# A change to a kernel

A Trainium2 kernel in Tile. Each change is traced through the code before it is run; then its result is given, and at the end why.

## The inputs

From the reference program:

~~~python
D_MODEL = 1024
BATCH = 1
SEQ = 128
DEPTH = 2
DEC_BATCH = 1
DEC_SEQ = 256
PAST_LEN = 128
GRID_W = 64
HEAD_DIM = 64
HY_CH = 256
NA_HEADS = 6
GQA_Q_HEADS = 6
GQA_KV_HEADS = 2
MIX_WIDTH = HY_CH + NA_HEADS * HEAD_DIM + GQA_Q_HEADS * HEAD_DIM
IN_WIDTH = 3 * HY_CH + 3 * NA_HEADS * HEAD_DIM + (GQA_Q_HEADS + 2 * GQA_KV_HEADS) * HEAD_DIM
D_FF = 2816
N_ADA = 9
SHORT_CONV = 3
HY_BANDS = 16
HY_EMB = 1 + 2 * HY_BANDS
HY_FILT_W = 64
HY_DECAY_TARGET = 1e-2
HY_FAST_PCT = 0.3
HY_SLOW_PCT = 1.5
NA_ROWS = 8
NA_COLS = 16
NA_QCOLS = 16
NA_KCOLS = 32
GQA_WINDOW = 128
BLK = 128
ROPE_BASE = 10000.0
EPS = 1e-6
NEG_INF = -1e30
kernel_name = "hymba_style_hyena_natten_swa_diffusion_step"
~~~

The reference program's inputs, by name, type and shape:

~~~text
x_prompt: float32 [1, 128, 1024]
x_sample: float32 [1, 256, 1024]
cache_na_k: float32 [1, 2, 128, 6, 64]
cache_na_v: float32 [1, 2, 128, 6, 64]
cache_gqa_k: float32 [1, 2, 128, 2, 64]
cache_gqa_v: float32 [1, 2, 128, 2, 64]
c: float32 [1, 1024]
c_ctx: float32 [1024]
ada_w: float32 [2, 1024, 9216]
ada_b: float32 [2, 9216]
norm_g: float32 [2, 3, 1024]
ffn_w1: float32 [2, 2, 1024, 2816]
ffn_w3: float32 [2, 2, 1024, 2816]
ffn_w2: float32 [2, 2, 2816, 1024]
w_in: float32 [2, 1024, 2560]
w_out: float32 [2, 1024, 1024]
hy_conv_w: float32 [2, 3, 768]
hy_conv_b: float32 [2, 768]
hy_filt_w1: float32 [2, 33, 64]
hy_filt_b1: float32 [2, 64]
hy_filt_w2: float32 [2, 64, 64]
hy_filt_b2: float32 [2, 64]
hy_filt_w3: float32 [2, 64, 512]
hy_freq: float32 [2, 2, 64]
hy_skip: float32 [2, 256]
na_q_g: float32 [2, 64]
na_k_g: float32 [2, 64]
na_rpb: float32 [2, 6, 15, 31]
gqa_q_g: float32 [2, 64]
gqa_k_g: float32 [2, 64]
gqa_sink: float32 [2, 6]
~~~

## The kernel

This version passes the check below. Parts that the changes do not touch are left out, as marked.

~~~python
import math
import numpy as np
import concourse.bass as bass
from concourse import mybir
F32 = mybir.dt.float32
F32R = mybir.dt.float32r
I32 = mybir.dt.int32
BF16 = mybir.dt.bfloat16
AF = mybir.ActivationFunctionType
ALU = mybir.AluOpType
P = 128
D = 1024
KD = D // P
NCTX = 128
NLAT = 256
NT = NCTX + NLAT
DEPTH = 2
D_FF = 2816
MF = D_FF // P
MG = 3
W2CUT = ((0, 8), (8, 15), (15, 22))
NRAW = 4
NTP = 50
# ... lines 24 to 38 stand in the diff
LATE0 = 1
PAIRD = True
LDEL = 2
HDVE = (1, 3, 5, 7)
NADA = 9
HD = 64
NH = 6
HY = 256
# ... lines 47 to 54 left out
for _name, _w in (
    ("ada_b", DEPTH * NADA * KD), ("norm_g", DEPTH * 3 * KD), ("conv_w", DEPTH * 3 * 6), ("conv_b", DEPTH * 6),
    ("skip", DEPTH * 2), ("naq", DEPTH), ("nak", DEPTH), ("fb", 2), ("freq", 2), ("fscale", 3), ("sel", 4),
# ... lines 58 to 68 left out
def _build(ctx, tc, nc, A):
    cst = ctx.enter_context(tc.tile_pool(name="cst", bufs=1))
    rawp = ctx.enter_context(tc.tile_pool(name="rawp", bufs=NRAW))
    hip = ctx.enter_context(tc.tile_pool(name="hip", bufs=NSPL))
    lop = ctx.enter_context(tc.tile_pool(name="lop", bufs=NSPL))
    adap = ctx.enter_context(tc.tile_pool(name="adap", bufs=NADAB))
    tp = ctx.enter_context(tc.tile_pool(name="tp", bufs=NTP))
    ptp = ctx.enter_context(tc.tile_pool(name="ptp", bufs=1))
    smp = ctx.enter_context(tc.tile_pool(name="smp", bufs=16))
    psp = ctx.enter_context(tc.tile_pool(name="psp", bufs=4, space=bass.MemoryType.PSUM))
    ctx.enter_context(tc.manual_schedule())
    V, S, T = nc.vector, nc.scalar, nc.tensor
    def tt(name, dt=F32, w=388):
        return tp.tile([P, w], dt, tag="t", name=name)
    def ps(name, tag="b"):
        return psp.tile([P, 512], F32, tag=tag, name=name)
    def sm(name, w=64, dt=F32):
        t = smp.tile([P, 64], dt, tag="s", name=name)
        return t[:, :w]
    def load(src, dst):
        nc.sync.dma_start(out=dst, in_=src)
        return dst
    side = load
    def order2(nk, n, flip):
        if flip:
            return [(k, i) for i in range(n) for k in range(nk)]
        return [(k, i) for k in range(nk) for i in range(n)]
    xT = [cst.tile([P, NT], F32, name=f"xT{j}") for j in range(KD)]
    cb = cst.tile([P, 2, D], F32, name="cb")
    ct = cb[:, 0, :KD * 32].rearrange("p (k o) -> p k o", o=32)
    sml = cst.tile([P, NSM], F32, name="sml")
    ident = cst.tile([P, P], F32, name="ident")
    kft = [None, cst.tile([P, 6, HY], F32, name="kft1")]
    def small(name, i, n=1):
        o = SM[name][0] + i
        return sml[:, o:o + n]
    mod = [cst.tile([P, NADA, KD, 2], F32, name=f"mod{l}") for l in range(DEPTH)]
    gsc = [cst.tile([P, 3, KD, 2], F32, name=f"gsc{l}") for l in range(DEPTH)]
    gb0 = cst.tile([P, KD], F32, name="gb0")
    junk = cst.tile([P, D], BF16, name="junk")
    mh = [cst.tile([P, 386], F32R, name=f"mh{k}") for k in range(KD)]
    ml = [cst.tile([P, 386], F32R, name=f"ml{k}") for k in range(KD)]
    accq = cst.tile([P, NT], F32, name="accq")
    ones = cst.tile([P, P], F32, name="ones")
    V.memset(ones, 1.0)
    def split(src, hi, lo):
        S.activation(hi, src, AF.Copy)
        V.tensor_tensor(lo, src, hi.bitcast(F32), op=ALU.subtract)
    jobs = []
    for l in range(DEPTH):
        for f in range(2):
            jobs += [(A["w13a"][l, f, k], 2 * MG * P) for k in range(KD)]
            jobs += [(A["w13"][l, f, m, q], KD * P) for m in range(MF - MG) for q in range(2)]
            for j in range(KD):
                jobs += [(A["w2"][l, f, j, :, a * P:b * P], (b - a) * P) for a, b in W2CUT]
            if f == 0:
                for g in (0, 1, 2, 3, 6, 5, 4):
                    if g == 6:
# ... lines 127 to 134 stand in the diff
    def issue(upto):
        while state["dma"] < min(upto, len(jobs)):
            src, n = jobs[state["dma"]]
            raw = rawp.tile([P, 1024], F32, tag="raw", name="raw")
            load(src, raw[:, :n])
            raws[state["dma"]] = raw
            state["dma"] += 1
    def ahead(upto=None):
        lim = state["cur"] + AHEAD if upto is None else upto
        while state["split"] < min(lim, len(jobs)):
            c = state["split"]
            issue(c + 1)
            raw, n = raws.pop(c), jobs[c][1]
            hi = hip.tile([P, 1024], F32R, tag="hi", name="whi")
            lo = lop.tile([P, 1024], F32R, tag="lo", name="wlo")
            split(raw[:, :n], hi[:, :n], lo[:, :n])
            splits[c] = hi, lo
            state["split"] += 1
            issue(c + NRAW)
    def get():
        b = state["cur"]
        ahead(b + 1)
        state["cur"] += 1
        return splits.pop(b)
    adaq = []
    def ada_load():
        if pend:
            u = pend.pop()
            w = adap.tile([P, D], F32, tag="ada", name="adaw")
            load(A["ada"][u], w)
            adaq.append((u, w))
    def ada_half(l, p, j, v, w):
        i, kind = divmod(p, 3)
        if kind == 1:
            dst, scale = gsc[l][:, i, j, v:v + 1], small("norm_g", (l * 3 + i) * KD + j)
        else:
            dst, scale = mod[l][:, p, j, v:v + 1], 0.5 if p in (2, 8) else 1.0
        V.tensor_tensor_reduce(
            out=junk, in0=w, in1=cb[:, v, :], scale=scale, scalar=small("ada_b", (l * NADA + p) * KD + j),
            op0=ALU.mult, op1=ALU.add, accum_out=dst,
        )
    def ada_tables(l):
        for p in (2, 8):
            t = small("ada_b", (l * NADA + p) * KD, KD)
# ... lines 179 to 188 left out
        V.tensor_tensor(t, t, g.to_broadcast([P, n, 2]), op=ALU.add)
# ... lines 190 to 208 left out
    def ada_tick(rate):
        credit[0] += 2 * rate
        while credit[0] >= 1.0:
            credit[0] -= 1.0
            ada_next()
    def need(l, p, j):
        while (l, p, j) not in done:
            ada_next()
    firsts = {}
    def chunk_load(c):
        a, b = CHUNK[c]
        n = (b - a) * P
        firsts[c] = [[tt("adw", w=NT) for _ in range(2)] for _ in range(KD)]
        for k in range(KD):
            for q in range(2):
                load(A["ada0"][q, k, :, a * P:b * P], firsts[c][k][q][:, :n])
    adm = {}
    def chunk_rows(c):
# ... lines 227 to 233 left out
        rows = tt("adr", w=NT)
        S.activation(rows[:, :n], pm[:, :n], AF.Copy)
        adm[c] = pm, rows
    def chunk_cols(c):
        a, b = CHUNK[c]
        n = b - a
        pm, rows = adm.pop(c)
# ... lines 241 to 250 left out
        done.update((0, p, j) for p in range(2) for j in range(a, b))
    def mm3(out, a, b, start, stop):
        (ah, al), (bh, bl) = a, b
        T.matmul(out, ah, bh, start=start, stop=False)
        T.matmul(out, ah, bl, start=False, stop=False)
        T.matmul(out, al, bh, start=False, stop=stop)
# ... lines 257 to 260 left out
        V.tensor_scalar(a, ss, inv, EPS, op0=ALU.mult, op1=ALU.add)
        V.tensor_scalar(r.bitcast(I32), a.bitcast(I32), 1, None, op0=ALU.logical_shift_right)
        G.tensor_scalar(r.bitcast(I32), r.bitcast(I32), -1.0, float(0x5F3759DF), op0=ALU.mult, op1=ALU.add)
        for _ in range(3):
# ... lines 265 to 269 left out
    def square_chunk(j):
        acc = accq
        sq = acc if j == 0 else tt("sq", w=NT)
        S.activation(sq, xT[j], AF.Square)
        if j:
            V.tensor_tensor(acc, acc, sq, op=ALU.add)
# ... lines 276 to 292 left out
    def stats2(r, dg=None):
        dg = spread_r(r) if dg is None else dg
        pr = ps("pr")
        T.matmul(pr[:, :NT], ones, dg, start=True, stop=True)
        R = tt("R", w=NT)
# ... lines 298 to 305 left out
    def explicit(l, i, R, ks):
        hs = [tt("h", w=NT) for _ in ks]
# ... lines 308 to 320 left out
    def update(l, p, j, py):
        need(l, p, j)
        for v, a, b in SEG:
            V.scalar_tensor_tensor(
                xT[j][:, a:b], py[:, a:b], mod[l][:, p, j, v:v + 1], xT[j][:, a:b], op0=ALU.mult, op1=ALU.add
            )
    def ffn(l, f, first, after):
# ... lines 328 to 337 left out
        PP = [ps(f"up{n}", "ab"[n % 2]) for n in range(2 * MG)]
        hk = []
        for k in range(KD):
            if first and k:
                first(k)
            hi, lo = get()
# ... lines 344 to 357 left out
            elif k == STAT[f][1]:
                R = stats2(rs)
# ... lines 360 to 387 left out
        for m in range(MG, MF):
            PQ = [ps(f"up{q}", "ab"[q]) for q in range(2)]
# ... lines 390 to 392 left out
            if m == MG:
                W = [get(), get()]
                for k in range(KD):
# ... lines 396 to 398 left out
                    if not first and 8 + k in HPLAN[f]:
                        hk += explicit(l, i, R, HPLAN[f][8 + k])
                    if PAIRD and k == LATE0:
                        late(0, PP[0], PP[1])
                ahead()
                if PAIRD or first:
                    late(m, *PQ)
                    continue
            else:
                for q in range(2):
                    W = get()
                    for k in range(KD):
                        up(q, W, k)
                    ahead()
                    if q == 0:
                        ada_tick(rate[0])
            t1 = tt("t1", w=NT)
            S.activation(t1, PQ[0][:, :NT], AF.Silu)
            V.tensor_tensor(t1, PQ[1][:, :NT], t1, op=ALU.mult)
            finish(m, t1)
            if m > MG:
                ada_tick(rate[0])
# ... lines 421 to 424 left out
        for j in range(KD):
            py = ps("dn", "a")
            for a, b in W2CUT:
                hi, lo = get()
                for k in range(a, b):
                    s = slice((k - a) * P, (k - a + 1) * P)
                    mm3(py[:, :NT], (hi[:, s], lo[:, s]), G[k], k == 0, k == MF - 1)
                if b < MF or j < DLATE:
                    ahead()
                    if b < MF and j < KD - 1:
                        ada_tick(rate[1])
            update(l, 2 if f == 0 else 8, j, py)
            after(j)
# ... lines 438 to 446 stand in the diff
        V.tensor_scalar(kq, arg, 1.0 / (2.0 * math.pi), MAGIC, op0=ALU.mult, op1=ALU.add)
        V.tensor_scalar(kq, kq, MAGIC, None, op0=ALU.subtract)
        c1 = 6.28125
        c2 = float(np.float32(0.0019350051879882812))
        c3 = 2.0 * math.pi - c1 - c2
# ... lines 452 to 458 stand in the diff
            self.feats = load(A["feats"], tt("feats", w=NT)[:33])
            load(A["sml"], sml)
            self.fw2 = load(A["fw2"], tt("fw2", w=HD))
        def load_b(self):
            self.w3 = [load(A["fw3"][:, i * HY:(i + 1) * HY], tt("w3", w=HY)) for i in range(2)]
        def load_c(self):
# ... lines 465 to 494 stand in the diff
            pt = [ps("taps") for _ in range(DEPTH)]
            rows = [slice(l * HD, (l + 1) * HD) for l in range(DEPTH)]
            c = slice(t * P, (t + 1) * P)
            for i in range(2):
                for l in range(DEPTH):
# ... lines 500 to 547 stand in the diff
        def work(budget):
            for g in list(bg):
                if budget <= 0:
                    return
                try:
                    budget -= next(g)
                except StopIteration:
                    bg.remove(g)
        def drain(g):
            while g in bg:
                try:
                    next(g)
                except StopIteration:
                    bg.remove(g)
        X = {}
        def loads():
            X["dft"] = dft = [tt(f"dft{i}", w=384 if i == 0 else HY) for i in range(7)]
            side(A["dft0"], dft[0])
            for i in range(6):
                side(A["dft1"][:, i], dft[1 + i])
        def loads2():
            X["nakg"] = side(A["rows"][l, :, 518:], tt("nakg", w=NT))
# ... lines 570 to 574 left out
        def loads3():
            X["gqg0"] = side(A["rows"][l, :, :384], tt("gqg0", w=NT))
            X["gqg1"] = side(A["rows"][l, :, 384:518], tt("gqg1", w=P + 6))
# ... lines 578 to 583 left out
        nq8 = sm("nq8", 1)
        V.tensor_scalar(nq8, small("naq", l), 0.125, None, op0=ALU.mult)
        uc, tm = {}, {}
        def conv(n):
# ... lines 588 to 590 left out
            for v, a, e in SEG:
                S.activation(
# ... lines 593 to 595 left out
            w3 = [small("conv_w", (l * 3 + q) * 6 + n) for q in range(3)]
            V.tensor_scalar(o[:, 1:386], up[:, 0:385], w3[0], small("conv_b", l * 6 + n), op0=ALU.mult, op1=ALU.add)
            for q in (1, 2):
                V.scalar_tensor_tensor(o[:, 1:386], up[:, q:q + 385], w3[q], o[:, 1:386], op0=ALU.mult, op1=ALU.add)
# ... lines 600 to 602 left out
        for grp in range(2):
            for i in range(3):
                pu[grp * 3 + i] = ps(f"hy{i}", "ab"[grp])
            for kb in range(4):
                hi, lo = get()
                for kk, i in order2(2, 3, kb == 3):
                    k = kb * 2 + kk
                    s = slice(kk * 384 + i * P, kk * 384 + (i + 1) * P)
                    mm3(pu[grp * 3 + i][:, :386], (hi[:, s], lo[:, s]), (mh[k], ml[k]), k == 0, k == KD - 1)
                ahead()
                if (grp, kb) == (0, HYS[0]):
                    rs = stats1()
                if (grp, kb) == (0, 3):
                    dg = spread_r(rs)
                ada_tick(MIXRATE[l][grp])
                if (grp, kb) == (1, HYS[1]):
                    R = stats2(rs, dg)
                if grp == 1 and kb > HYS[1]:
                    n = KD // (3 - HYS[1]) if HYS[1] != 0 else 3
                    c = kb - HYS[1] - 1
                    hn = explicit(l, 1, R, range(n * c, min(n * c + n, KD)))
                    settle(hk)
                    hk = hn
                    tm[c] = deferred(pu[c], R, "hyt")
        Y = [[None, None] for _ in range(KD)]
        def emit_y(t, src):
            Y[t] = [tt(f"yh{t}", F32R, NT), tt(f"yl{t}", F32R, NT)]
            split(src, *Y[t])
        def conv_bg():
            settle(hk)
            yield 1.0
            for n in [n for n in range(6) if n not in tm]:
                tm[n] = deferred(pu[n], R, "hyt")
                yield 0.55
            for n in range(6):
                conv(n)
                yield 1.2
# ... lines 640 to 665 stand in the diff
            nh = n // HD
            ss = sm("ss", 3 * nh)
            for t in range(3):
                q2 = tt("q2", w=NT)
                S.activation(q2[:, :n], pts[t][:, lo:lo + n], AF.Square)
                V.tensor_reduce(
                    ss[:, t * nh:(t + 1) * nh], heads(q2[:, :n]), axis=mybir.AxisListType.X, op=ALU.add
                )
            return rsqrt(ss, 3 * nh, 1.0 / HD)
        def scaled(dst, src, r, t, n):
            nh = n // HD
            V.tensor_tensor(
                heads(dst), heads(src),
                r[:, t * nh:(t + 1) * nh].rearrange("p (h o) -> p h o", o=1).to_broadcast([P, nh, HD]), op=ALU.mult,
            )
        def turn(srcs, i, name):
            pt = ps(name)
            for t in range(3):
                T.transpose(pt[:, t * P:(t + 1) * P], srcs[t][:, i * P:(i + 1) * P], ident)
            return pt
        def na_post(pts, isk):
# ... lines 687 to 695 left out
            for i in range(3):
                pt = turn(pts, i, "qkt")
                if isk:
                    S.activation(X["kTN0"][:, i * P:(i + 1) * P], pt[:, :P], AF.Copy, scale=small("nak", l))
                    S.activation(X["kTN"][i][:, P:], pt[:, P:NT], AF.Copy, scale=small("nak", l))
                else:
                    S.activation(X["qTN"][i], pt[:, :NT], AF.Copy, scale=nq8)
            if isk:
                kg = tt("kg", w=NT)
# ... lines 705 to 711 stand in the diff
            K1, K2 = kft[l][:, 0:3], kft[l][:, 3:6]
# ... lines 713 to 719 stand in the diff
                S.activation(zT[t], pz[:, :HY], AF.Copy)
# ... lines 721 to 727 stand in the diff
                else:
                    f = slice((ft - 1) * P, ft * P)
                    for n, mat in enumerate((Cl, Sl)):
                        for t in range(2):
                            T.matmul(
                                pre[:, n * HY:(n + 1) * HY], mat[t][:, f], zT[1 + t], start=(t == 0), stop=(t == 1)
                            )
                zr, zi = pre[:, :HY], pre[:, HY:]
                a, b, c, d = tt("ya", w=HY), tt("yb", w=HY), tt("yc", w=HY), tt("yd", w=HY)
                V.tensor_tensor(a, zr, K1[:, ft], op=ALU.mult)
                V.tensor_tensor(b, zi, K2[:, ft], op=ALU.mult)
                V.tensor_tensor(c, zi, K1[:, ft], op=ALU.mult)
                V.tensor_tensor(d, zr, K2[:, ft], op=ALU.mult)
                if ft < 2:
                    V.tensor_tensor(c[0:1], zi[0:1], K2[0:1, ft], op=ALU.mult)
                    V.memset(b[0:1], 0.0)
                    V.memset(d[0:1], 0.0)
                V.tensor_tensor(a, a, b, op=ALU.add)
                V.tensor_tensor(c, c, d, op=ALU.subtract)
                Yf.append((a, c))
                yield 2.0
# ... lines 749 to 755 stand in the diff
                    T.matmul(pc[:, P:NT], Yf[1 + f][0][:, cs], Cl[f], start=(f == 0), stop=False)
                    T.matmul(pc[:, P:NT], Yf[1 + f][1][:, cs], SiL[f], start=False, stop=(f == 1))
                y = tt("yhy", w=NT)
                for v, a, b in SEG:
                    zz = slice(1 + v + a, 1 + v + b)
                    V.scalar_tensor_tensor(
                        y[:, a:b], z[c][:, zz], small("skip", l * 2 + c), pc[:, a:b], op0=ALU.mult, op1=ALU.add
                    )
# ... lines 764 to 771 stand in the diff
        def hyena():
            yield from conv_bg()
# ... lines 774 to 783 stand in the diff
            pass
        def unit(kind, i, qi):
            u = Unit()
            u.kind, u.i, u.qi, u.n = kind, i, qi, 2 - qi
            return u
        def un_bias(u):
# ... lines 790 to 792 left out
                u.mask = [X["gmask"][u.qi]] * 2
        def un_norm(u):
            nm, n = u.nm, u.n
            sums, rec = nm[:, 4:4 + 2 * n], nm[:, 12:12 + 2 * n]
            if u.kind == "G":
                V.tensor_tensor(sums, sums, nm[:, 8:8 + 2 * n], op=ALU.add)
# ... lines 799 to 805 stand in the diff
                q, k0, k1 = X["qTN"][i], X["kTN0"][:, i * P:(i + 1) * P], X["kTN"][i]
            else:
                q, k0, k1 = X["qTG"][i], X["kTG0"], X["kTG"]
            u.sc = [ps("sc0"), ps("sc1")]
            o = [slice(e * HD, (e + 1) * HD) for e in range(2)]
            qs = slice((1 + u.qi) * P, (2 + u.qi) * P)
            for e in range(2):
                T.matmul(u.sc[e][:, :NT], q[o[e], qs], k1[o[e]], start=True, stop=True)
            if n == 2:
                for e in range(2):
                    T.matmul(u.sc[e][:, NT:512], q[o[e], 0:P], k0[o[e]], start=True, stop=True)
            nm = u.nm = sm("nm", 16)
            pr2 = tt("pr2", w=2 * P) if n == 2 else None
            u.pr = [[(tt("pr0", w=NT), NT)] for e in range(2)]
            if n == 2:
                for e in range(2):
                    u.pr[e].append((pr2[:, e * P:(e + 1) * P], P))
            for e in range(2):
                V.tensor_tensor_reduce(
                    out=u.pr[e][0][0], in0=u.sc[e][:, :NT], in1=u.mask[e], scale=-1.0, scalar=3.0e38, op0=ALU.add,
                    op1=ALU.min, accum_out=nm[:, e * n:e * n + 1],
                )
                if n == 2:
                    V.tensor_reduce(
                        nm[:, 2 * e + 1:2 * e + 2], u.sc[e][:, NT:512], axis=mybir.AxisListType.X, op=ALU.max,
# ... lines 831 to 835 left out
        def un_exp(u):
            nm, n = u.nm, u.n
            if n == 2:
                for e in range(2):
                    S.activation(
                        u.pr[e][1][0], u.sc[e][:, NT:512], AF.Exp, bias=nm[:, 2 * e + 1:2 * e + 2],
                        accum_out=nm[:, 5 + 2 * e:6 + 2 * e],
                    )
            for e in range(2):
                pr = u.pr[e][0][0]
                S.activation(
                    pr, pr, AF.Exp, scale=-1.0, bias=nm[:, e * n:e * n + 1], accum_out=nm[:, 4 + e * n:5 + e * n]
                )
            if u.kind == "G":
                S.activation(nm[:, 8:8 + 2 * n], nm[:, 8:8 + 2 * n], AF.Exp)
        pts2 = {}
        def un_turn(u):
            if u.qi == 0:
# ... lines 854 to 860 stand in the diff
                    T.transpose(pp[:, NT:512], u.pr[e][1][0], ident)
                w = NT if u.qi else 512
                o = e * 896 + u.qi * 512
                S.activation(PT[:, o:o + w], pp[:, :w], AF.Copy)
        def un_pv(u):
            i = u.i
            PT = pts2.pop((u.kind, i))
            py = ps("py", "a")
            vs = []
# ... lines 870 to 875 stand in the diff
                    vs.append(
                        [X["vG"][:, c], X["vcG"][:, c]]
                        + [X["vG"][:, t * P + e * HD:t * P + (e + 1) * HD] for t in (1, 2)]
                    )
            for e in range(2):
                T.matmul(py[e * HD:(e + 1) * HD, :P], vs[e][0], PT[:, e * 896 + NT:e * 896 + 512], start=True, stop=True)
            for n in range(3):
                for e in range(2):
                    T.matmul(
                        py[e * HD:(e + 1) * HD, P:NT].rearrange("p (a c) -> p a c", a=2), vs[e][1 + n],
                        PT[:, e * 768:e * 768 + 1024].rearrange("p (a c) -> p a c", a=2)[
# ... lines 887 to 891 left out
        hs = [unit(kind, i, qi) for kind in "NG" for i in range(3) for qi in range(2)]
        slot_n = [0]
        def slot():
            s = slot_n[0]
            slot_n[0] += 1
            if s == 0:
                un_bias(hs[0])
                un_bias(hs[1])
            if s + 2 < len(hs):
                un_bias(hs[s + 2])
            if s < len(hs):
                un_score(hs[s])
            if 0 <= s - 1 < len(hs):
                un_norm(hs[s - 1])
            if 0 <= s - 3 < len(hs) and hs[s - 3].qi:
                un_pv(hs[s - 3])
            if 0 <= s - 2 < len(hs):
# ... lines 909 to 916 stand in the diff
            n = nh * HD
            a = tt("ra", w=NT)
            b = tt("rb", w=NT)
            V.tensor_tensor(heads(a[:, :n]), heads(src), tab[:, 0:1].to_broadcast([P, nh, HD]), op=ALU.mult)
            sv = src.rearrange("p (h f s q) -> p h f s q", f=2, s=2, q=16)
            bv = b[:, :n].rearrange("p (h f s q) -> p h f s q", f=2, s=2, q=16)
            tv = tab[:, 1].rearrange("p (o f s q) -> p o f s q", o=1, f=2, s=2)
            for s in range(2):
                V.tensor_tensor(
                    bv[:, :, :, s], sv[:, :, :, 1 - s], tv[:, :, :, s].to_broadcast([P, nh, 2, 16]), op=ALU.mult
                )
            V.tensor_tensor(a[:, :n], a[:, :n], b[:, :n], op=ALU.add)
            return a
        qr, kr = {}, {}
        def gq_post(pts):
            r = normalise(pts, 0, 384)
            yield 1.6
            yield 0.05
            for t in range(3):
                scaled(pts[t], pts[t], r, t, 384)
                V.tensor_tensor(pts[t], pts[t], X["gqg0"], op=ALU.mult)
                yield 0.95
                if t:
                    qr[t] = rot(pts[t], 6, t)
                    yield 1.5
                else:
                    qr[t] = pts[t]
            yield 0.05
            X["qTG"] = [tt(f"qTG{i}", w=NT) for i in range(3)]
            for i in range(3):
                S.activation(X["qTG"][i], turn(qr, i, "gt")[:, :NT], AF.Copy, scale=0.125)
            yield 0.1
        def gk_post(pts):
            r = normalise(pts, 0, P)
            vG = X["vG"] = tt("vG", w=NT)
            for t in range(3):
                S.activation(vG[:, t * P:(t + 1) * P], pts[t][:, P:256], AF.Copy)
            nsnk = sm("nsnk", 18)
            snk = X["gqg1"][:, P:P + 6].rearrange("p (e i) -> p i e", e=2)
            V.tensor_scalar(nsnk[:, 0:6].rearrange("p (i e) -> p i e", e=2), snk, -1.0, None, op0=ALU.mult)
            V.tensor_copy(
                nsnk[:, 6:18].rearrange("p (m c) -> p m c", c=2),
                nsnk[:, 0:6].rearrange("p (m o) -> p m o", o=1).to_broadcast([P, 6, 2]),
# ... lines 960 to 970 left out
                yield 0.8
            nc.gpsimd.dma_start(out=A["o_gk"][l], in_=pts[0][:, :P])
            nc.gpsimd.dma_start(out=A["o_gv"][l], in_=vG[:, :P])
            yield 0.05
            pt = turn(kr, 0, "gk")
# ... lines 976 to 1032 stand in the diff
            S.activation(
                h[:, a:b], h[:, a:b], AF.Identity, scale=gsc[0][:, 0, j, v:v + 1], bias=mod[0][:, 0, j, v:v + 1]
            )
        split(h, mh[j][:, :NT], ml[j][:, :NT])
    xr = {}
    def start_x(c, R):
# ... lines 1039 to 1095 stand in the diff
            for v in range(2):
                S.activation(cb[:, v], cb[:, v], AF.Silu)
    def into(l, i):
        def run(j):
            need(l, 3 * i + 1, j)
            need(l, 3 * i, j)
            square_chunk(j)
            prep_chunk(l, i, j)
        return run
    def out(j):
        load(xT[j], A["o_x"][:, j])
# ... lines 1107 to 1110 left out
def _shape_constants():
    c = {}
    c["ident"] = np.eye(P, dtype=np.float32)
    feats = np.zeros((33, NT), np.float32)
    decay = np.zeros((P, 3, HY), np.float32)
    dft0 = np.zeros((P, 3 * P), np.float32)
    dft1 = np.zeros((P, 6, NLAT), np.float32)
    fscale = np.zeros((P, 3), np.float32)
    max_decay = math.log(1e-2) / 0.3
    min_decay = math.log(1e-2) / 1.5
    deltas = np.abs(np.linspace(min_decay, max_decay, HY, dtype=np.float32))
    bands = np.linspace(1e-4, 15, 16, dtype=np.float32)
    for L, c0 in ((NCTX, 0), (NLAT, NCTX)):
# ... lines 1124 to 1127 left out
        feats[:, c0:c0 + L] = f.T
        dec = np.exp((-t[:, None] * deltas).astype(np.float64))
        n = np.arange(L)
        th = 2.0 * np.pi * ((n[:, None] * n[None, :]) % (2 * L)) / (2 * L)
        C, Sn = np.cos(th), np.sin(th)
        Sf = Sn.copy()
        Sf[:, 0] = np.where(n % 2 == 0, 1.0, -1.0)
        Si = Sf.T
# ... lines 1136 to 1166 left out
def _na_indices():
    rows, cols = NLAT // 64, 64
    q = np.arange(NLAT)
    qr, qc = q // cols, q % cols
    lo = np.clip(qc - 8, 0, cols - 16)
# ... lines 1172 to 1176 left out
def _layout(I):
    f32 = np.float32
    a, fscale = _shape_constants()
# ... lines 1180 to 1183 left out
    X = np.concatenate([np.asarray(I["x_prompt"][0]), np.asarray(I["x_sample"][0])], 0)
# ... lines 1185 to 1204 left out
    row, col = np.arange(P)[:, None], np.arange(4)[None]
    put("sel", ((row // 64 == col // 2) & (row % 32 == col % 2)).astype(f32))
    a["sml"] = sml
    rows = np.concatenate(
# ... lines 1209 to 1217 left out
    ct = np.zeros((P, KD, 32), f32)
# ... lines 1219 to 1256 left out
def kernel(**inputs):
# ... lines 1258 to 1262 left out
    A = {}
    for name, arr in arrays.items():
        A[name] = nc.dram_tensor(name, arr.shape, mybir.dt.from_np(arr.dtype), kind="ExternalInput").ap()
    for name, shape in OUTS.items():
        A[name] = nc.dram_tensor(name, shape, F32, kind="ExternalOutput").ap()
    with tile.TileContext(nc) as tc:
        build(tc, A)
    res = run_bass_kernel_spmd(nc, [arrays], core_ids=[0]).results[0]
    X = np.asarray(res["o_x"]).transpose(1, 0, 2).reshape(D, NT).T
# ... lines 1272 to 1279 left out
~~~

## The check

Each version is built for the chip and then run in the instruction-level simulator with its race detector on. The run must end, and the outputs must be finite and agree with the reference within bounds. A version can fail by a data race, a semaphore race, a deadlock, NaN or inf, wrong values, a read of memory that it has not written, or a refusal by the build. The simulator fills memory that was never written with NaN and refuses most reads of bytes that still belong to an earlier tile. Tile gives a tile its slot at its first write; tiles of one tag take their slots in the order in which the code first writes them, while other ready work may be reordered; a deadlock over slots is found when the kernel is built. The race detector takes semaphore waits and drains, with what follows from them, as order. Queue order serves between TensorE's matmuls and transposes, except in the row-tile case below; on another engine it does not order a compute instruction's write after an earlier compute instruction's read, whatever the distance. It also counts as data races, when nothing orders them, two engines on one PSUM bank and 32-partition quadrant, reads included; two matmuls from different row tiles of one tiling mode into one bank and quadrant; and two Pool instructions in which different Q7 cores both read or both write the same 16 partitions, the cores being counted from each operand's start partition. A wait on an engine's compute instruction covers its earlier compute instructions. Most reads of SBUF or PSUM bytes last written under another tensor's name are refused, padding included.

## Change 1, to the kernel above

~~~diff
--- before.py
+++ after.py
@@ -24,15 +24,12 @@
 NSPL = 4
 AHEAD = 3
 NADAB = 3
-RATE = ((0.76, 0.635), (0.63, 0.515), (0.69, 0.66), (0.065, 0))
-MIXRATE = ((0.75, 0, 0, 0), (0.45, 0, 0, 0))
-BUD = (1.55, 3.3, 1.3)
-SLOTADA = (6, 0.3, 0.0)
+RATE = ((0.8, 0.72), (0.63, 0.515), (0.69, 0.66), (0.065, 0))
+MIXRATE = ((0.75, 0, 0.5), (0.3, 0, 0.3))
+BUD = (2.0, 3.0, 1.9)
 CHUNK = ((0, 3), (3, 6), (6, 8))
-TAGS = (True, False, True)
 GA = 2
 DLATE = 8
-WLATE = False
 HYS = (1, 0)
 STAT = ((0, 2), (2, 4))
 HPLAN = ({4: (0, 1), 5: (2, 3), 6: (4, 5), 7: (6, 7)}, {4: (0, 1), 5: (2, 3), 6: (4, 5), 7: (6, 7)})
@@ -127,8 +124,8 @@
                         jobs += [(A["wkv"][l, :, k * 1024:(k + 1) * 1024], 1024) for k in range(2)]
                     else:
                         jobs += [(A["win"][l, g, :, k * 768:(k + 1) * 768], 768) for k in range(4)]
-                for g in range(2):
-                    jobs += [(A["woa"][l, g, :, k * 768:(k + 1) * 768], 768) for k in (1, 2, 3, 0)]
+                for g, k in ((0, 1), (0, 2), (0, 3), (1, 1), (1, 2), (1, 3), (0, 0), (1, 0)):
+                    jobs.append((A["woa"][l, g, :, k * 768:(k + 1) * 768], 768))
                 jobs += [(A["wob"][l, :, k * 1024:(k + 1) * 1024], 1024) for k in range(2)]
     state = {"dma": 0, "split": 0, "cur": 0}
     raws, splits = {}, {}
@@ -438,9 +435,7 @@
             ahead()
             if j < KD - 2:
                 ada_tick(rate[1])
-    def sin_layer(pin, i, out):
-        fb = sm("fbm", 1)
-        V.tensor_tensor(fb, small("fb", i), small("freq", i), op=ALU.mult)
+    def sin_arg(pin, i, fb):
         arg = tt("arg", w=NT)
         S.activation(arg, pin, AF.Identity, scale=small("freq", i), bias=fb)
         kq = tt("kq", w=NT)
@@ -452,7 +447,7 @@
         for c in (c1, c2, c3):
             V.scalar_tensor_tensor(arg, kq, -c, arg, op0=ALU.mult, op1=ALU.add)
         V.tensor_scalar(arg, arg, PI_IN, -PI_IN, op0=ALU.min, op1=ALU.max)
-        S.activation(out, arg, AF.Sin)
+        return arg
     class Filters:
         def load_a(self):
             self.fw1 = load(A["fw1"], tt("fw1", w=P)[:33])
@@ -465,30 +460,33 @@
             decay = rawp.tile([P, 1024], F32, tag="raw", name="decay")
             load(A["decay"], decay[:, :3 * HY].rearrange("p (t c) -> p t c", t=3))
             self.decay = [decay[:, t * HY:(t + 1) * HY] for t in range(3)]
-            dftl = rawp.tile([P, 1024], F32, tag="raw", name="dftl")
-            load(A["dft1"][:, 0:4], dftl.rearrange("p (i c) -> p i c", i=4))
-            self.dftl = dftl
             self.dft0 = load(A["dft0"][:, 0:2 * P], tt("dft0", w=2 * P))
+            self.dftl = [load(A["dft1"][:, i], tt("dftl", w=HY)) for i in range(4)]
         def first(self):
+            S.activation(junk[:, 0:1], ones[:, 0:1], AF.Sin)
             p1 = ps("f1")
             T.matmul(p1[:, :NT], self.fw1, self.feats, start=True, stop=True)
-            self.h1 = tt("h1", w=NT)
-            sin_layer(p1[:, :NT], 0, self.h1)
+            self.fb = sm("fbm", 2)
+            V.tensor_tensor(self.fb, small("fb", 0, 2), small("freq", 0, 2), op=ALU.mult)
+            self.arg = sin_arg(p1[:, :NT], 0, self.fb[:, 0:1])
         def second(self):
+            h1 = tt("h1", w=NT)
+            S.activation(h1, self.arg, AF.Sin)
             p2 = ps("f2")
             for l in range(DEPTH):
                 r = slice(l * HD, (l + 1) * HD)
-                T.matmul(p2[r, :NT], self.fw2[r], self.h1[r], start=True, stop=True)
-            self.h2 = tt("h2", w=NT)
+                T.matmul(p2[r, :NT], self.fw2[r], h1[r], start=True, stop=True)
             self.p2 = p2
-        def second_sin(self):
-            sin_layer(self.p2[:, :NT], 1, self.h2)
             self.wsd = [tt("wsd", w=HY) for _ in range(2)]
             V.tensor_tensor(self.wsd[0], self.w3[0], self.w3[1], op=ALU.add)
             V.tensor_tensor(self.wsd[1], self.w3[1], self.w3[0], op=ALU.subtract)
+        def third(self):
+            self.arg = sin_arg(self.p2[:, :NT], 1, self.fb[:, 1:2])
+        def fourth(self):
+            self.h2 = tt("h2", w=NT)
+            S.activation(self.h2, self.arg, AF.Sin)
+            self.sd = []
         def taps(self, t):
-            if t == 0:
-                self.sd = []
             S2 = adap.tile([P, D], F32, tag="ada", name="taps")
             S2 = S2.rearrange("p (i l c) -> p i l c", i=2, l=DEPTH)
             self.sd.append(S2)
@@ -500,48 +498,38 @@
                     T.matmul(
                         pt[l][:, i * HY:(i + 1) * HY], self.h2[rows[l], c], self.wsd[i][rows[l]], start=True, stop=True
                     )
-            dec = self.decay[t].rearrange("p (o c) -> p o c", o=1)
             for l in range(DEPTH):
-                V.tensor_tensor(
-                    S2[:, :, l], pt[l].rearrange("p (i c) -> p i c", i=2), dec.to_broadcast([P, 2, HY]), op=ALU.mult
-                )
+                for i in range(2):
+                    V.tensor_tensor(S2[:, i, l], pt[l][:, i * HY:(i + 1) * HY], self.decay[t], op=ALU.mult)
             if t < 2:
                 p0 = [ps("tap0") for _ in range(DEPTH)]
                 for l in range(DEPTH):
-                    T.matmul(p0[l][0:1, :HY], self.h2[rows[l], t * P:t * P + 1], self.w3[0][rows[l]], start=True, stop=True)
-                for l in range(DEPTH):
-                    V.tensor_tensor(S2[0:1, 0, l], p0[l][0:1, :HY], self.decay[t][0:1], op=ALU.mult)
-                    V.scalar_tensor_tensor(
-                        S2[0:1, 1, l], p0[l][0:1, :HY], -1.0, self.decay[t][0:1], op0=ALU.mult, op1=ALU.mult
-                    )
-        def spectrum(self, ft):
-            if ft == 0:
-                kft[0] = ptp.tile([P, 1792], F32, tag="PT", name="kft0")[:, :6 * HY].rearrange("p (i c) -> p i c", i=6)
-            f = 0 if ft == 0 else ft - 1
-            fs = slice(f * P, (f + 1) * P)
-            if ft == 0:
-                C, Sn = [[(self.dft0[:, i * P:(i + 1) * P], 0)] for i in range(2)]
-            else:
-                C, Sn = [
-                    [(self.dftl[:, (2 * i + t) * HY:(2 * i + t + 1) * HY], 1 + t) for t in range(2)] for i in range(2)
-                ]
-            sc = small("fscale", ft)
-            for mats, which, row in ((C, 0, False), (Sn, 1, False), (Sn, 0, True)):
-                if row and ft == 2:
-                    continue
-                p = ps("kf")
-                o = p[0:1] if row else p
-                for n, (mat, t) in enumerate(mats):
                     T.matmul(
-                        o, mat[:, 0:1] if row else mat[:, fs],
-                        self.sd[t][:, which].rearrange("p l c -> p (l c)"),
-                        start=(n == 0), stop=(n == len(mats) - 1),
+                        p0[l][0:1, :HY], self.h2[rows[l], t * P:t * P + 1], self.w3[0][rows[l]], start=True, stop=True
                     )
                 for l in range(DEPTH):
-                    d = kft[l][:, (0 if which == 0 and not row else 3) + ft]
-                    S.activation(
-                        d[0:1] if row else d, o[:, l * HY:(l + 1) * HY], AF.Copy, scale=sc[0:1] if row else sc
-                    )
+                    for i in range(2):
+                        S.activation(S2[0:1, i, l], p0[l][0:1, :HY], AF.Copy, scale=-1.0 if i else 1.0)
+        def spectrum(self, ft, part):
+            if kft[0] is None:
+                kft[0] = ptp.tile([P, 1792], F32, tag="PT", name="kft0")[:, :6 * HY].rearrange("p (i c) -> p i c", i=6)
+            which, row = ((0, False), (1, False), (0, True))[part]
+            q = 1 if part else 0
+            if ft == 0:
+                mats = [(self.dft0[:, q * P:(q + 1) * P], 0)]
+            else:
+                mats = [(self.dftl[2 * q + t][:, (ft - 1) * P:ft * P], 1 + t) for t in range(2)]
+            sc = small("fscale", ft)
+            p = ps("kf")
+            o = p[0:1] if row else p
+            for n, (mat, t) in enumerate(mats):
+                T.matmul(
+                    o, mat[:, 0:1] if row else mat, self.sd[t][:, which].rearrange("p l c -> p (l c)"),
+                    start=(n == 0), stop=(n == len(mats) - 1),
+                )
+            for l in range(DEPTH):
+                d = kft[l][:, 3 * q + ft]
+                S.activation(d[0:1] if row else d, o[:, l * HY:(l + 1) * HY], AF.Copy, scale=sc[0:1] if row else sc)
     filters = Filters()
     def mixer(l, after):
         bg = []
@@ -640,26 +628,38 @@
             for c in range(2):
                 V.tensor_tensor(uc[c][:, 1:386], uc[c][:, 1:386], uc[2 + c][:, 1:386], op=ALU.mult)
             yield 0.95
-        def project(n, kper, mid):
-            pt = [ps(f"pj{t}", "a") for t in range(3)]
-            for kb in range(KD // kper):
+        class Project:
+            def __init__(self, n, kper):
+                self.n, self.kper, self.kb = n, kper, 0
+                self.pt = [ps(f"pj{t}", "a") for t in range(3)]
+            def step(self):
+                n, kper, kb = self.n, self.kper, self.kb
                 hi, lo = get()
                 for kk, t in order2(kper, 3, kb == KD // kper - 1):
                     k = kb * kper + kk
                     s = slice(kk * n, (kk + 1) * n)
                     c = slice(t * P, (t + 1) * P)
-                    mm3(pt[t][:, :n], (mh[k][:, c], ml[k][:, c]), (hi[:, s], lo[:, s]), k == 0, k == KD - 1)
+                    mm3(
+                        self.pt[t][:, :n], (mh[k][:, c], ml[k][:, c]), (hi[:, s], lo[:, s]), k == 0, k == KD - 1
+                    )
                 ahead()
-                ada_tick(MIXRATE[l][2])
+                self.kb += 1
+            def out(self):
+                res = []
+                for t in range(3):
+                    o = tt("pj", w=NT)
+                    S.activation(o[:, :self.n], self.pt[t][:, :self.n], AF.Copy)
+                    res.append(o)
+                return res
+        def project(n, kper, budget):
+            pr = Project(n, kper)
+            for kb in range(KD // kper):
+                pr.step()
                 if kb < KD // kper - 1:
-                    mid(kb)
-            out = []
-            for t in range(3):
-                o = tt("pj", w=NT)
-                S.activation(o[:, :n], pt[t][:, :n], AF.Copy)
-                out.append(o)
-            mid(KD // kper - 1)
-            return out
+                    work(budget)
+            res = pr.out()
+            work(budget)
+            return res
         def heads(ap):
             return ap.rearrange("p (h d) -> p h d", d=HD)
         def normalise(pts, lo, n):
@@ -705,7 +705,7 @@
                 V.tensor_tensor(kg, pts[0], X["nakg"], op=ALU.mult)
                 nc.gpsimd.dma_start(out=A["o_nk"][l], in_=kg)
             yield 0.5
-        spare = ["a"]
+        spare = ["b"]
         def fft():
             Cc, Sc, SiC = (X["dft"][0][:, i * P:(i + 1) * P] for i in range(3))
             Cl, Sl, SiL = X["dft"][1:3], X["dft"][3:5], X["dft"][5:7]
@@ -713,7 +713,7 @@
             z, x0 = [uc[0], uc[1]], [uc[4], uc[5]]
             zT = [tt(f"zT{t}", w=HY) for t in range(3)]
             for t in range(3):
-                pz = ps("pz", spare[0] if TAGS[0] else "b")
+                pz = ps("pz", spare[0])
                 for c in range(2):
                     o = 1 if t == 0 else 2 + t * P
                     T.transpose(pz[:, c * P:(c + 1) * P], z[c][:, o:o + P], ident)
@@ -721,7 +721,7 @@
             yield 0.1
             Yf = []
             for ft in range(3):
-                pre = ps("zf", spare[0] if TAGS[1] else "b")
+                pre = ps("zf", spare[0])
                 if ft == 0:
                     T.matmul(pre[:, :HY], Cc, zT[0], start=True, stop=True)
                     T.matmul(pre[:, HY:], Sc, zT[0], start=True, stop=True)
@@ -749,7 +749,7 @@
             yield 0.1
             for c in range(2):
                 cs = slice(c * P, (c + 1) * P)
-                pc = ps("cv", spare[0] if TAGS[1] else "b")
+                pc = ps("cv", spare[0])
                 T.matmul(pc[:, :P], Yf[0][0][:, cs], Cc, start=True, stop=False)
                 T.matmul(pc[:, :P], Yf[0][1][:, cs], SiC, start=False, stop=True)
                 for f in range(2):
@@ -764,8 +764,6 @@
                     V.tensor_tensor(y[:, a:b], y[:, a:b], x0[c][:, zz], op=ALU.mult)
                 emit_y(c, y)
                 yield 1.8
-        def whole(kb):
-            work(BUD[0])
         def add(g, first=False):
             bg.insert(0, g) if first else bg.append(g)
             return g
@@ -774,10 +772,10 @@
             yield 0.05
             yield from fft()
         hy_it = add(hyena())
-        pq = project(384, 2, whole)
+        pq = project(384, 2, BUD[0])
         q_it = add(na_post(pq, False), True)
         loads2()
-        pk = project(384, 2, whole)
+        pk = project(384, 2, BUD[0])
         k_it = add(na_post(pk, True), True)
         loads3()
         class Unit:
@@ -799,7 +797,7 @@
             V.reciprocal(rec, sums)
             for e in range(2):
                 for c, (pr, w) in enumerate(u.pr[e]):
-                    V.tensor_scalar(pr[:, :w], pr[:, :w], rec[:, e * n + c:e * n + c + 1], None, op0=ALU.mult)
+                    nc.gpsimd.tensor_scalar(pr[:, :w], pr[:, :w], rec[:, e * n + c:e * n + c + 1], None, op0=ALU.mult)
         def un_score(u):
             i, n = u.i, u.n
             if u.kind == "N":
@@ -854,7 +852,7 @@
                 pts2[u.kind, u.i] = ptp.tile([P, 1792], F32, tag="PT", name="PT")
             PT = pts2[u.kind, u.i]
             for e in range(2):
-                pp = ps(f"pp{e}", spare[0] if TAGS[2] else "b")
+                pp = ps(f"pp{e}")
                 for kk in range(3):
                     T.transpose(pp[:, kk * P:(kk + 1) * P], u.pr[e][0][0][:, kk * P:(kk + 1) * P], ident)
                 if u.n == 2:
@@ -870,6 +868,7 @@
             for e in range(2):
                 if u.kind == "N":
                     c = slice((2 * i + e) * HD, (2 * i + e + 1) * HD)
+                    vN = X["vN"]
                     vs.append([vN[0][:, c], X["vcN"][:, c], vN[1][:, c], vN[2][:, c]])
                 else:
                     c = slice(e * HD, (e + 1) * HD)
@@ -909,8 +908,6 @@
                 un_turn(hs[s - 2])
             if s < len(hs):
                 un_exp(hs[s])
-            if s >= SLOTADA[0]:
-                ada_tick(SLOTADA[1 + l])
             work(BUD[2])
         def rot(src, nh, t):
             tab = X["rope"][:, t - 1]
@@ -976,57 +973,73 @@
             S.activation(X["kTG0"], pt[:, :P], AF.Copy)
             S.activation(X["kTG"][:, P:], pt[:, P:NT], AF.Copy)
             yield 0.1
-        pkv = project(256, 4, lambda kb: work(BUD[1]))
+        pkv = project(256, 4, BUD[1])
         gk_it = add(gk_post(pkv), True)
-        pg = project(384, 2, whole)
-        gq_it = add(gq_post(pg))
-        vN = project(384, 2, whole)
-        nc.gpsimd.dma_start(out=A["o_nv"][l], in_=vN[0])
+        pg = project(384, 2, BUD[0])
+        gq_it = add(gq_post(pg), True)
+        held = {}
+        def piece(po, g, k):
+            kb, kk = divmod(k, 2)
+            if (g, kb) not in held:
+                held[g, kb] = get()
+            hi, lo = held[g, kb]
+            for i in range(3):
+                s = slice(kk * 384 + i * P, kk * 384 + (i + 1) * P)
+                mm3(po[i][:, :NT], (hi[:, s], lo[:, s]), Y[k], k == 2, k == 1)
+            if kk:
+                del held[g, kb]
+            ahead()
         drain(q_it)
         drain(k_it)
-        drain(hy_it)
-        def wout_block(po, n, kb, kper, run=True):
-            hi, lo = get()
-            nb = KD // kper
-            for kk, i in order2(kper, n, kb == nb - 1):
-                k = ((kb + 1) % 4 if n == 3 else kb) * kper + kk
-                s = slice(kk * n * P + i * P, kk * n * P + (i + 1) * P)
-                mm3(
-                    po[i][:, :NT], (hi[:, s], lo[:, s]), Y[k], kb == 0 and kk == 0, kb == nb - 1 and kk == kper - 1
-                )
-            if run or not WLATE:
-                ahead()
-        while slot_n[0] < 6:
+        pv = Project(384, 2)
+        for s in range(4):
             slot()
+            pv.step()
+        X["vN"] = pv.out()
+        nc.gpsimd.dma_start(out=A["o_nv"][l], in_=X["vN"][0])
+        po = [[ps(f"po{i}", "a") for i in range(3)]]
+        slot()
+        piece(po[0], 0, 2)
+        slot()
         drain(gk_it)
         drain(gq_it)
-        for _ in range(2):
+        for k in (3, 4, 5):
             slot()
-        spare[0] = "b"
-        po = [ps(f"po{i}", "a") for i in range(3)]
-        wout_block(po, 3, 0, 2)
-        while slot_n[0] < len(hs):
+            piece(po[0], 0, k)
             slot()
-        wout_block(po, 3, 1, 2)
-        while slot_n[0] < len(hs) + 3:
-            slot()
-        wout_block(po, 3, 2, 2)
-        wout_block(po, 3, 3, 2, False)
-        for i in range(3):
-            update(l, 5, i, po[i])
-            after(i)
+        slot()
+        piece(po[0], 0, 6)
+        slot()
+        spare[0] = "a"
+        po.append([ps(f"po{i}", "b") for i in range(3)])
+        piece(po[1], 1, 2)
+        slot()
+        for g, k in ((1, 3), (0, 7), (1, 4), (1, 5), (1, 6), (1, 7)):
+            piece(po[g], g, k)
+            work(BUD[2])
+            ada_tick(MIXRATE[l][2])
+        drain(hy_it)
+        for g in range(2):
+            for k in range(2):
+                piece(po[g], g, k)
+            for i in range(3):
+                update(l, 5, 3 * g + i, po[g][i])
+                after(3 * g + i)
+        po = [ps(f"po{i}", "ab"[i]) for i in range(2)]
+        for kb in range(2):
+            hi, lo = get()
+            for kk, i in order2(4, 2, kb == 1):
+                k = kb * 4 + kk
+                s = slice((kk * 2 + i) * P, (kk * 2 + i + 1) * P)
+                mm3(po[i][:, :NT], (hi[:, s], lo[:, s]), Y[k], k == 0, k == KD - 1)
+            if kb == 0:
+                ahead()
+                ada_tick(MIXRATE[l][2])
+        for i in range(2):
+            update(l, 5, 6 + i, po[i])
+            after(6 + i)
             if i == 0:
                 ahead()
-        for g, n, kper in ((1, 3, 2), (2, 2, 4)):
-            po = [ps(f"po{i}", "b" if g == 1 else "ab"[i]) for i in range(n)]
-            for kb in range(KD // kper):
-                wout_block(po, n, kb, kper, kb < KD // kper - 1)
-                ada_tick(MIXRATE[l][3])
-            for i in range(n):
-                update(l, 5, 3 * g + i, po[i])
-                after(3 * g + i)
-                if i == 0:
-                    ahead()
     def start_h(j):
         h = xr[j]
         for v, a, b in SEG:
@@ -1039,57 +1052,62 @@
         xr[c] = tt("xr", w=NT)
         V.tensor_tensor(xr[c], xT[c], R, op=ALU.mult)
     def start(j, mid=False):
+        F = filters
         if mid:
             if j in (1, 4):
                 chunk_rows((j + 2) // 3)
             return
         if j == 0:
-            F = filters
             F.load_a()
-            for c in range(KD // 2):
+            F.load_b()
+            for c in range(KD):
                 load(A["xT"][:, c], xT[c])
-            F.load_b()
-            for c in range(KD // 2, KD):
-                load(A["xT"][:, c], xT[c])
+            load(A["ct"], ct)
+            load(A["ident"], ident)
             F.load_c()
-            load(A["ident"], ident)
-            load(A["ct"], ct)
             chunk_load(0)
             issue(2)
             F.first()
-            for c in range(3):
+            for c in range(4):
                 square_chunk(c)
             F.second()
-            F.second_sin()
-            for c in range(3, KD):
+            square_chunk(4)
+            F.third()
+            for c in range(5, KD):
                 square_chunk(c)
+            F.fourth()
             S.activation(ct[:, :, 0:2], ct[:, :, 0:2], AF.Silu)
+            F.taps(0)
             r = stats1()
-            for t in range(3):
-                F.taps(t)
+            F.taps(1)
+            F.taps(2)
+            chunk_load(1)
             ada_tables(0)
-            chunk_load(1)
-            F.spectrum(0)
+            F.spectrum(0, 0)
+            F.spectrum(0, 1)
+            F.spectrum(0, 2)
             R = stats2(r)
-            start_x(0, R)
             ahead(1)
-            F.spectrum(1)
-            start_x(1, R)
             chunk_rows(0)
-            F.spectrum(2)
+            for c in range(3):
+                start_x(c, R)
+            F.spectrum(1, 0)
             chunk_cols(0)
+            F.spectrum(1, 1)
             start_h(0)
             start_h(1)
             ahead(2)
-            issue(3)
+            issue(4)
             chunk_load(2)
-            for c in range(2, KD):
+            for c in range(3, KD):
                 start_x(c, R)
             return
         if j in (2, 5):
             chunk_cols((j + 1) // 3)
         if j + 1 < KD:
             start_h(j + 1)
+        if j < 4:
+            F.spectrum(*((1, 2), (2, 0), (2, 1))[j - 1])
         if j == 6:
             load(A["crow"], cb)
         elif j == 7:
~~~

### Trace

1. The diff, hunk by hunk.
 - Constants: new RATE, MIXRATE and BUD; TAGS, SLOTADA and WLATE go.
 - Jobs: `woa` blocks come in the order (0,1),(0,2),(0,3),(1,1),(1,2),(1,3),(0,0),(1,0).
 - Filters: `sin_layer` is split. `dftl` moves from the raw pool to four tag "t" tiles. `taps` writes per `i`, and its row 0 is written by ScalarE. `spectrum(ft, part)` may run after `start(0)`.
 - Mixer: class `Project`; `spare` starts at "b"; fft uses `spare[0]`, un_turn uses "b"; `un_norm` scales on GpSimd; `vN` is kept in X.
 - Tail: slots run interleaved with `pv.step()` and `piece(...)`; `drain(hy_it)` moves from before the slots to after them.
 - start: reordered, `issue(4)`, spectrum parts at j = 1..3.

2. Names: do the removed constants have readers left? Uses of TAGS, SLOTADA and WLATE are removed in the same diff. `MIXRATE[l][2]` exists in both triples. Closed on the printed lines.

3. Filters. The row-0 write loses the multiply by `decay[t][0:1]`. The decay is `exp(-t*deltas)`; at t = 0 it would be 1, provided the partly omitted setup puts t = 0 in row 0 of tiles 0 and 1. The sign -1 for i = 1 is kept. `fb` is two columns of one tile, and `small("fb", 0, 2)` spans two entries. Spectrum calls are (0,0),(0,1),(0,2),(1,0),(1,1), then (1,2),(2,0),(2,1): all eight that existed before.

4. Filter tiles. `sd` holds the three "ada" slots until `spectrum(2, 1)` at j = 3. Could an `ada` load block the sync queue? `issue(4)` has already fetched jobs 0 to 3, which cover k = 0..3. Lines inside that loop are left out, so nothing firm follows. In the raw pool decay takes one slot, and its last read is in `taps(2)`, before the third and fourth raw jobs.

5. GpSimd `tensor_scalar` in `un_norm`: `pr` and `rec` are SBUF tiles, all starting at partition 0, so the operand memory is legal. Tile orders the Vector reciprocal before it and the transpose after it.

6. Weight order. `piece` gets: k=2 takes (0,1), k=4 (0,2), k=6 (0,3); then (1,2) takes (1,1), (1,4) takes (1,2), (1,6) takes (1,3), then (0,0) and (1,0). This matches the job list. Each piece covers 384 columns of a 768-column block.

7. Y and vN readiness. Pair i is finished by un_pv in slot 2i+4. Slot 4 gives Y[2], then `piece(po[0], 0, 2)`. Slot 6 gives Y[3], 8 gives Y[4], 10 gives Y[5], 12 gives Y[6], 14 gives Y[7], each before its piece. `X["vN"]` is set after slots 0..3 and first read in slot 4. qTG is drained before slot 6, the first "G" score. All close.

8. PSUM tags. In slots, sc0, sc1, pp0 and pp1 take four "b" banks; po[0] takes three "a" and py the fourth. After slot 13 no score or turn remains, so po[1] can take three "b" banks.

9. Split pool. Let `piece(0,6)` get block c. `ahead` leaves c..c+3 in four slots. `piece(1,2)` gets c+1 while c is held, then `ahead` splits c+4 with no free slot until `piece(1,3)` releases c+1. PE can reach that unless slot 14's `work` puts an fft PSUM tile on "a" behind py, whose ScalarE read follows the blocked split. That is a possible cycle, dependent on hyena's progress.

10. The PT pool. `ptp = ... bufs=1`. `spectrum` does `kft[0] = ptp.tile([P, 1792], F32, tag="PT", name="kft0")`. un_turn does `ptp.tile([P, 1792], F32, tag="PT", name="PT")`, first written by `S.activation(PT[:, o:o + w], pp[:, :w], AF.Copy)` in slot 2. In layer 0 that one slot is kft0's until fft's last read, `V.tensor_tensor(d, zr, K2[:, ft], ...)` with ft = 2. Previously `drain(hy_it)` stood before every slot. Now it stands after slot 14. Has fft passed ft = 2 by slot 2 anyway?

11. Count hyena's nexts. conv_bg: 1, then 3 deferred (tm already holds 0, 1, 2), then 6 conv, then 1 = 11. The 0.05 yield makes 12, zT 13, ft = 0, 1, 2 are 14, 15, 16. `work` makes one pass over bg, so one next per generator per call. Calls before slot 2's un_turn: pq 4, pk 4, pkv 2, pg 4, slots 0 and 1 give 2: 16 at the very most.

12. That maximum needs hyena served every time. It is last in the list: q_it, k_it, gk_it and gq_it are all inserted first. In slot 0 the budget is 1.9 and gq's first yield takes 1.6, leaving 0.3, with gk_it also ahead of hyena unless it has ended. In pg the budget is 2.0, shared with gk (a 0.8 step is printed), k_it and perhaps q_it. Some costs are left out, but one missed call is enough. Then kft0 is still to be read when PT is first written.

13. Follow it. ScalarE's PT copy waits for kft0's release, hence for Vector's ft = 2 products. Those need zT, written by `S.activation(zT[t], pz...)`, or `pre` from PE. If zT comes later in code order, it sits behind the PT copy on ScalarE. If only ft steps remain, PE still meets slot 3's score and turn tiles on "b", whose release needs the exp and PT copies queued on ScalarE behind the block. The kernel uses `tc.manual_schedule()`, which suggests code order per engine. The cycle is PT copy, kft0 release, fft, ScalarE. Layer 1 is free of it, since kft1 is in cst.

14. Weighing. The kft0/PT cycle in layer 0 is met first and is nearly certain from the counts; the split-pool cycle of step 9 comes later and is only possible. The remaining doubt is the omitted yield costs and any reordering that would lift the fft work past the PT copy. The forecast is a slot deadlock found at build.

Verdict before the run: it deadlocks (chance of passing: 23 in 100).

### Result

The version deadlocked.

~~~text
DeadlockException: Deadlock detected!
Tile PT_4243 (needed by I-4249, InstActivation from kernel.py::862) is waiting for a slot of tag 'PT' (without tag= or offset=, a tile's tag is its name) of pool 'ptp' (bufs=1); all of that tag's slots are held by kft0_356.
Tile gk_4262 (needed by I-4263, InstMatmult from kernel.py::684) is waiting for a slot of tag 'b' of pool 'psp' (bufs=4); all of that tag's slots are held by pp0_4244, pp1_4250, sc0_4226, sc1_4227.
If the tiles on a line above must be live at the same time, raise bufs= for their tag or give some of them another tag.
  line 1286, in kernel: with tile.TileContext(nc) as tc:
~~~

## Trying a fix

Steps 10 to 13: PT_4243, un_turn's first copy, waits for kft0_356 in the one `ptp` slot; gk_4262 waits behind it on "b". Layer 0's fft must issue its last K2 read before the slots; a second PT buffer would likely overrun SBUF.

~~~diff
--- before.py
+++ after.py
@@ -720,5 +720,5 @@
                 S.activation(zT[t], pz[:, :HY], AF.Copy)
             yield 0.1
-            Yf = []
+            Yf = X["Yf"] = []
             for ft in range(3):
                 pre = ps("zf", spare[0])
@@ -992,4 +992,6 @@
         drain(q_it)
         drain(k_it)
+        while l == 0 and len(X.get("Yf", ())) < 3:
+            next(hy_it)
         pv = Project(384, 2)
         for s in range(4):
~~~

The third append follows every kft0 read, so the PT copy comes after them in code order; the inverse transforms and all of layer 1 still overlap the slots. Live tag "t" tiles, roughly 45 to 50 of 50 with left-out lines guessed, are the main risk. Step 9's split cycle needs fft matmuls still pending in slot 14; layer 1's printed yields make that unlikely. Passing is more likely than not. Chance of passing: 69 in 100.

The patched version passed the check.

The pass bears out the cause, in the simulator and not on a chip. "before the slots" is stricter than needed: before slot 2's PT copy would do, so the loop could also stand there, untested. The tile count of 45 to 50 is a guess at left-out lines. The patch cures the fault and gives up layer 0's overlap of slots 0 and 1 with whatever steps of conv and the forward transforms were still left.

## Why change 1 failed

The rule: a tag whose slots are all held, here its only one, takes no new tile until an old tile's last use. That use may not wait, directly or through other engines and slots, for work queued behind the new tile's first write. `drain(hy_it)` ahead of the first slot used to guarantee this in layer 0, whatever the yields cost; a budget of `work` calls guarantees nothing.

On a chip. The build stops while the instructions are being ordered, so no program exists and nothing reaches a chip.

The trace in hindsight. Steps 10 to 12 decided it. Their counts hold on the printed lines: 16 calls at most against 16 nexts.

Step 13 is false in "PE still meets slot 3's score and turn tiles": the waiting tile is `gk_4262`, the transpose in `gk_post`, and the four holders are likely slot 2's scores and turns.

Step 12 rested partly on left-out yield costs; the result settles that hyena had not finished with `kft0`. Step 3 assumed t = 0 in a left-out line; the patched version keeps that row-0 write and passed.

Step 4 is false in two places, neither of which bears on the deadlock. `spectrum(0, 2)` is the last reader of `sd[0]`, so only two "ada" slots stay held until `spectrum(2, 1)`. And `issue(4)` fetches nothing: `issue(2)` and the `issue(c + NRAW)` inside `ahead(1)` and `ahead(2)` have already fetched jobs 0 to 4.

Step 9's count holds: c to c+3 fill four slots, then c+4 is asked for. The patched version keeps `piece` and its `ahead()` as they were and passed, so that cycle did not close in either layer. The printed condition for it, an fft PSUM tile still to come in slot 14, was likely not met.

To carry over. When a drain of a background generator moves later, list every tile its remaining steps still read, and check whether a tile that needs one of their slots is now first written before those reads, and whether the reads then wait for work behind that write. Count generator steps against `work` calls.
